# A change to a kernel

A Trainium2 kernel in Tile. Each change is traced through the code before it is run; then its result is given, and at the end why.

## The inputs

From the reference program:

~~~python
D_MODEL = 1024
BATCH = 1
SEQ = 256
DEPTH = 2
GRID_W = 64
CTX_LEN = 256
ATT_HEADS = 8
ATT_HEAD_DIM = 64
ATT_QK_DIM = ATT_HEADS * 2 * ATT_HEAD_DIM
ATT_V_DIM = ATT_HEADS * 2 * ATT_HEAD_DIM
Q_BLOCK = 128
ROPE_BASE = 10000.0
ROPE_PAIRS = ATT_HEAD_DIM // 4
SSD_D_INNER = 2 * D_MODEL
SSD_HEAD_DIM = 64
SSD_HEADS = SSD_D_INNER // SSD_HEAD_DIM
SSD_GROUPS = 8
SSD_STATE = 128
SSD_CONV = 5
SSD_CHUNK = 128
SSD_CONV_DIM = SSD_D_INNER + 2 * SSD_GROUPS * SSD_STATE
D_FF = 4 * D_MODEL
N_BRANCH = 2
N_MOD = 6
IN_DIM = 2 * ATT_QK_DIM + ATT_V_DIM + SSD_D_INNER + SSD_CONV_DIM + 2 * SSD_HEADS + N_BRANCH * D_MODEL
kernel_name = 'hybrid_diffattn_ssd_dit_trunk'
~~~

The reference program's inputs, by name, type and shape:

~~~text
x: float32 [1, 256, 1024]
c: float32 [1, 1024]
ctx: float32 [1, 256, 1024]
c_ctx: float32 [1024]
ada_w: float32 [2, 1024, 6144]
ada_b: float32 [2, 6144]
norm_mix_g: float32 [2, 1024]
w_in: float32 [2, 1024, 11328]
conv_w: float32 [2, 5, 4096]
conv_b: float32 [2, 4096]
dt_bias_f: float32 [2, 32]
dt_bias_b: float32 [2, 32]
a_log_f: float32 [2, 32]
a_log_b: float32 [2, 32]
ssd_d: float32 [2, 32]
ssd_norm_g: float32 [2, 2048]
lambda_q1: float32 [2, 64]
lambda_k1: float32 [2, 64]
lambda_q2: float32 [2, 64]
lambda_k2: float32 [2, 64]
attn_subln_g: float32 [2, 128]
w_attn_o: float32 [2, 1024, 1024]
w_ssd_o: float32 [2, 2048, 1024]
w_out: float32 [2, 1024, 1024]
norm_mlp_g: float32 [2, 1024]
w_mlp1: float32 [2, 1024, 4096]
w_mlp2: float32 [2, 4096, 1024]
final_norm_g: float32 [1024]
~~~

## The kernel

This version passes the check below. Parts that the changes do not touch are left out, as marked.

~~~python
import math
from contextlib import ExitStack
import numpy as np
import concourse.bass as bass
import concourse.tile as tile
from concourse import mybir
from concourse._compat import with_exitstack
F32 = mybir.dt.float32
F32R = mybir.dt.float32r
BF16 = mybir.dt.bfloat16
I32 = mybir.dt.int32
AF = mybir.ActivationFunctionType
ALU = mybir.AluOpType
AX = mybir.AxisListType
PSUM = bass.MemoryType.PSUM
DRAM = bass.MemoryType.DRAM
P = 128
D = 1024
KD = D // P
SEQ = 256
TOK = 512
NT = 4
DEPTH = 2
G = 8
HPG = 4
HD = 64
KF = 4
NV = 8 + 8 + 16 + 160 + 32 + 16 + 1 + 48
VB = 288
@with_exitstack
def trunk(ctx, tc, x_in, c_in, c_col, ada_w, wt, wb, pv, rows, consts, fin_g, out):
    nc = tc.nc
    V, A, PE, GP = nc.vector, nc.scalar, nc.tensor, nc.gpsimd
    pool = lambda name, bufs=1, **kw: ctx.enter_context(tc.tile_pool(name=name, bufs=bufs, **kw))
# ... lines 35 to 38 left out
    dp = pool("dp", space=DRAM)
    pp = pool("pp", bufs=3, space=PSUM)
    pm = pool("pm", bufs=5, space=PSUM)
    onecol = cp.tile([P, 1], F32, name="onecol")
    V.memset(onecol, 1.0)
    cact_d = dp.tile([P, 2, D], F32, name="cact_d")
    modcs = []
    for l in range(DEPTH):
        modcs.append(cp.tile([P, 48, 2], F32, name=f"modc{l}"))
    def S_tile(i, n=TOK):
        return sp.tile([P, n], F32, tag=f"S{i}", name=f"S{i}")
    def raw_tile(src, n):
        raw = wp.tile([P, n], F32, tag="raw", name="raw", bufs=3)
        nc.sync.dma_start(raw, src)
        return raw
    def load_w(src, n=D, split=False):
        raw = raw_tile(src, n)
        hi = wp.tile([P, n], F32R, tag="whi", name="whi", bufs=3)
        A.copy(hi, raw)
        lo = wp.tile([P, n], F32R, tag="wlo", name="wlo", bufs=3)
        m = n // 2 if split else n
        GP.tensor_sub(lo[:, :m], raw[:, :m], hi[:, :m].bitcast(F32))
        if split:
            V.tensor_sub(lo[:, m:], raw[:, m:], hi[:, m:].bitcast(F32))
        return hi, lo
    def mm3(ps, w, xs, cols, first=True, last=True):
        hi, lo = w
        c = slice(*cols)
        nk = len(xs)
        for k, (xh, xl) in enumerate(xs):
            ks = slice(k * P, (k + 1) * P)
            PE.matmul(ps[:, c], lhsT=hi[:, ks], rhs=xh[:, c], start=first and k == 0, stop=False)
            PE.matmul(ps[:, c], lhsT=hi[:, ks], rhs=xl[:, c], start=False, stop=False)
            PE.matmul(ps[:, c], lhsT=lo[:, ks], rhs=xh[:, c], start=False, stop=last and k == nk - 1)
    def rsqrt_small(pl, y, x, shp):
        t = pl.tile(shp, F32, tag="nwt", name="nwt", bufs=2)
        V.tensor_scalar(t.bitcast(I32), x.bitcast(I32), 1, None, op0=ALU.logical_shift_right)
        V.tensor_scalar(y.bitcast(I32), t.bitcast(I32), -1.0, float(0x5F3759DF), op0=ALU.mult, op1=ALU.add)
        V.tensor_scalar(x, x, -0.5, None, op0=ALU.mult)
        for _ in range(3):
            V.tensor_mul(t, y, y)
            V.tensor_mul(t, t, x)
            V.scalar_tensor_tensor(out=y, in0=t, scalar=1.5, in1=y, op0=ALU.add, op1=ALU.mult)
    def rstd_bc(pl, parts, T, scale, eps, table=False):
        nt = T // P
        pss = []
        for t in range(nt):
            pss.append(pm.tile([P, 1], F32, tag="m", name="ps_ss"))
        for i, a in enumerate(parts):
            for t in range(nt):
                PE.matmul(pss[t], lhsT=a[:, t * P:(t + 1) * P], rhs=onecol, start=i == 0, stop=i == len(parts) - 1)
        m = pl.tile([P, nt], F32, tag="nm", name="nm", bufs=2)
        y = pl.tile([P, nt], F32, tag="ny", name="ny", bufs=2)
        for t in range(nt):
            V.tensor_scalar(m[:, t:t + 1], pss[t], scale, eps, op0=ALU.mult, op1=ALU.add)
        if table:
            r = pl.tile([P, nt], F32, tag="nr", name="nr", bufs=2)
            A.activation(r, m, AF.Sqrt)
            V.tensor_scalar(m, m, -0.5, None, op0=ALU.mult)
            V.reciprocal(y, r)
            V.tensor_mul(r, y, y)
            V.tensor_mul(r, r, m)
            V.scalar_tensor_tensor(out=y, in0=r, scalar=1.5, in1=y, op0=ALU.add, op1=ALU.mult)
        else:
            rsqrt_small(pl, y, m, [P, nt])
        pb = pm.tile([P, T], F32, tag="m", name="ps_bc")
        for t in range(nt):
            PE.matmul(pb[:, t * P:(t + 1) * P], lhsT=y[:, t:t + 1].to_broadcast([P, P]), rhs=ident,
                      start=True, stop=True)
        return pb
    def sumsq(pl, accs, src, T, f):
        if f == 0:
            A.activation(accs, src, AF.Square)
            return [accs]
        sq = pl.tile([P, T], F32, tag="sq", name="sq", bufs=2)
        A.activation(sq, src, AF.Square)
        if f == KD - 1:
            return [accs, sq]
        V.tensor_add(accs, accs, sq)
        return [accs]
    def ada(pl, ca, l, tiles, streams, split=(), load=None):
        for f in tiles:
            raw = (load or raw_tile)(ada_w[l, f], D)
            for s in streams:
                jt = "jka" if f in split else "jkv"
                junk = pl.tile([P, D], BF16, tag=jt, name=jt)
                if f in split:
                    pr = pl.tile([P, D], F32, tag="prod", name="prod", bufs=3)
                    GP.tensor_mul(pr, raw, ca[:, s, :])
                    A.activation(junk, pr, AF.Copy, scale=0.5, accum_out=modcs[l][:, f, s:s + 1])
                else:
                    V.tensor_tensor_reduce(out=junk, in0=raw, in1=ca[:, s, :], scale=0.5, scalar=0.0,
                                           op0=ALU.mult, op1=ALU.add, accum_out=modcs[l][:, f, s:s + 1])
    def ada_bias(l, f0, f1, ns):
        V.tensor_tensor(modcs[l][:, f0:f1, 0:ns], modcs[l][:, f0:f1, 0:ns],
                        pvs[l][:, 241 + f0:241 + f1].unsqueeze(2).to_broadcast([P, f1 - f0, ns]), op=ALU.add)
    def h_tiles():
        hs = []
        for k in range(KD):
            hi = hp.tile([P, TOK], F32R, tag=f"hh{k}", name=f"hh{k}")
            lo = hp.tile([P, TOK], F32R, tag=f"hl{k}", name=f"hl{k}")
            hs.append((hi, lo))
        return hs
    def make_h(pl, hs, xs, rb, aff, bof, s, k):
        a, b = s * SEQ, s * SEQ + SEQ
        t = pl.tile([P, SEQ], F32, tag="ht", name="ht", bufs=3)
        V.tensor_mul(t, xs[k][:, a:b], rb)
        V.tensor_scalar(t, t, aff[:, k, s:s + 1], bof[:, k, s:s + 1], op0=ALU.mult, op1=ALU.add)
        hi, lo = hs[k]
        A.copy(hi[:, a:b], t)
        GP.tensor_sub(lo[:, a:b], t, hi[:, a:b].bitcast(F32))
    def affine(l, f0, g0, ns):
        a = npool.tile([P, KD, 2], F32, tag=f"aff{f0}{l}", name=f"aff{f0}{l}")
        V.scalar_tensor_tensor(out=a[:, :, 0:ns], in0=modcs[l][:, f0:f0 + 8, 0:ns], scalar=1.0,
                               in1=pvs[l][:, g0:g0 + 8].unsqueeze(2).to_broadcast([P, KD, ns]), op0=ALU.add, op1=ALU.mult)
        return a
    npool = ctx.enter_context(tc.tile_pool(name="np", bufs=1))
    cst = cp.tile([P, 8 * P + 544], F32, name="cst")
    ident, Um, Lm, SLm, SUm, ones = (cst[:, i * P:(i + 1) * P] for i in range(6))
    Uc, Lc = cst[:, 6 * P + 544:7 * P + 544], cst[:, 7 * P + 544:8 * P + 544]
    cos = cst[:, 6 * P:6 * P + 256]
    sin = cst[:, 6 * P + 256:6 * P + 512]
    ind = cst[:, 6 * P + 512:6 * P + 544]
    pvs = []
    for l in range(DEPTH):
        pvs.append(cp.tile([P, NV], F32, name=f"pv{l}"))
    fing = cp.tile([P, KD], F32, name="fing")
    def load_consts():
        nc.sync.dma_start(cst[:, P:], consts[:, P:])
        nc.sync.dma_start(pvs[1], pv[1])
        nc.sync.dma_start(fing, fin_g)
    def v_mm(psv, toks, k, hi, lo, r, n):
        xh, xl = hs[k]
        for t in toks:
            ts_ = slice(t * P, (t + 1) * P)
            ps = psv[t]
            PE.matmul(ps[:, :n], lhsT=xh[:, ts_], rhs=hi[:, r], start=k == 0, stop=False)
            PE.matmul(ps[:, :n], lhsT=xl[:, ts_], rhs=hi[:, r], start=False, stop=False)
            PE.matmul(ps[:, :n], lhsT=xh[:, ts_], rhs=lo[:, r], start=False, stop=k == KD - 1)
    def v_ps(t):
        return pm.tile([P, TOK], F32, tag="m", name="ps_v")
    t1 = ctx.enter_context(tc.tile_pool(name="t1", bufs=1))
    parts = []
    with tc.tile_pool(name="t0", bufs=1) as t0:
        cact = t0.tile([P, 2, D], F32, name="cact")
        orow = t0.tile([1, P], F32, name="orow")
        V.memset(orow, 1.0)
        crs = []
        for s in range(2):
            cr = t0.tile([1, D], F32, name=f"cr{s}")
            nc.sync.dma_start(cr, c_in[s:s + 1, :])
            crs.append(cr)
        ccol = t0.tile([P, KD, 2], F32, name="ccol")
        nc.sync.dma_start(ccol, c_col)
        def early_raw(l, f):
            raw = t0.tile([P, D], F32, tag="eraw", name="eraw", bufs=11)
            nc.sync.dma_start(raw, ada_w[l, f])
            return raw
        scl, sft, wvs = {}, {}, {}
        scl[0] = early_raw(0, 8)
        xs = []
        for k in range(KD):
            t = S_tile(k)
            nc.sync.dma_start(t, x_in[:, k, :])
            xs.append(t)
        nc.sync.dma_start(ident, consts[:, 0:P])
        nc.sync.dma_start(pvs[0], pv[0])
        for s in range(2):
            for h in range(2):
                hs_ = slice(h * 512, h * 512 + 512)
                pc = pp.tile([P, 512], F32, tag="pp", name="ps_c")
                PE.matmul(pc, lhsT=orow, rhs=crs[s][:, hs_], start=True, stop=True)
                ct = t0.tile([P, 512], F32, tag="ct", name="ct", bufs=2)
                A.activation(ct, pc, AF.Tanh, scale=0.5)
                V.scalar_tensor_tensor(out=cact[:, s, hs_], in0=ct, scalar=1.0, in1=pc, op0=ALU.add, op1=ALU.mult)
        cth = t0.tile([P, KD, 2], F32, name="cth")
        A.activation(cth, ccol, AF.Tanh, scale=0.5)
        V.tensor_scalar(ccol, ccol, 0.5, None, op0=ALU.mult)
        V.scalar_tensor_tensor(out=ccol, in0=cth, scalar=1.0, in1=ccol, op0=ALU.add, op1=ALU.mult)
        for k in range(KD):
            sq = t0.tile([P, TOK], F32, tag="sq", name="sq", bufs=8)
            A.activation(sq, xs[k], AF.Square)
            parts.append(sq)
        def ttr(k):
            for s in range(2):
                junk = t0.tile([P, D], BF16, tag="jkv", name="jkv")
                V.tensor_tensor_reduce(out=junk, in0=scl[k], in1=cact[:, s, :], scale=0.5, scalar=0.0,
                                       op0=ALU.mult, op1=ALU.add, accum_out=modcs[0][:, 8 + k, s:s + 1])
        ttr(0)
        rb = rstd_bc(t0, parts, TOK, 1.0 / D, 1e-6, table=True)
        rbs2 = [rb[:, 0:SEQ], rb[:, SEQ:TOK]]
        ng0, ab0 = pvs[0][:, 0:8], pvs[0][:, 241:257]
        gb = t0.tile([P, KD], F32, name="gb")
        V.scalar_tensor_tensor(out=gb, in0=ab0[:, 8:16], scalar=1.0, in1=ng0, op0=ALU.add, op1=ALU.mult)
        aff1 = npool.tile([P, KD, 2], F32, name="aff0")
        hs = h_tiles()
        def loads(k):
            sft[k] = early_raw(0, k)
            if k:
                scl[k] = early_raw(0, 8 + k)
            w = t0.tile([P, 512], F32, tag="wraw", name="wraw", bufs=8)
            nc.sync.dma_start(w, wb[0, :, k * 512:(k + 1) * 512])
            wvs[k] = w
        def shift(k):
            ps = pp.tile([P, 2], F32, tag="pp", name="ps_ad")
            for q in range(KD):
                PE.matmul(ps, lhsT=sft[k][:, q * P:(q + 1) * P], rhs=ccol[:, q, :], start=q == 0, stop=q == KD - 1)
            V.tensor_scalar(modcs[0][:, k, :], ps, ab0[:, k:k + 1], None, op0=ALU.add)
        for k in range(KD):
            loads(k)
        load_consts()
        nc.sync.dma_start(cact_d, cact)
        v0 = [v_ps(t) for t in range(NT)]
        shift(0)
        for k in range(KD):
            if k:
                ttr(k)
            V.tensor_scalar(aff1[:, k, :], modcs[0][:, 8 + k, :], ng0[:, k:k + 1], gb[:, k:k + 1], op0=ALU.mult, op1=ALU.add)
            for s in range(2):
                make_h(t1, hs, xs, rbs2[s], aff1, modcs[0][:, 0:8, :], s, k)
            hi = wp.tile([P, 512], F32R, tag="whi", name="whi", bufs=3)
            A.copy(hi, wvs[k])
            lo = wp.tile([P, 512], F32R, tag="wlo", name="wlo", bufs=3)
            GP.tensor_sub(lo, wvs[k], hi.bitcast(F32))
            if k + 1 < KD:
                shift(k + 1)
            v_mm(v0, range(NT), k, hi, lo, slice(0, 512), 512)
    x_spill = [x_in[:, k, :] for k in range(KD)]
    for l in range(DEPTH):
        full = l < DEPTH - 1
        T = TOK if full else SEQ
# ... lines 270 to 272 left out
        widx = [0]
        def next_w(split=False):
            i = widx[0]
            widx[0] += 1
            return load_w(wt[l, i], split=split)
        lay = ExitStack()
        lp = lay.enter_context(tc.tile_pool(name=f"lp{l}", bufs=1))
        pvl = pvs[l]
        nmg, nlg, sng = pvl[:, 0:8], pvl[:, 8:16], pvl[:, 16:32]
        cw, cb, dch, subg = pvl[:, 32:192], pvl[:, 192:224], pvl[:, 224:240], pvl[:, 240:241]
        modc = modcs[l]
        def h_ctx():
            for k in range(KD):
                make_h(t1, hs, xs, rbs2[1], aff1, modc[:, 0:8, :], 1, k)
        if l:
            x_spill = []
            for k in range(KD):
                d = dp.tile([P, T], F32, tag=f"xd{k}", name=f"xd{k}")
                nc.sync.dma_start(d, xs[k][:, :T])
                x_spill.append(d)
        ph = ExitStack()
        wk = ph.enter_context(tc.tile_pool(name=f"wk{l}", bufs=1))
        def tmp(tag="th", bufs=2, n=TOK):
            return wk.tile([P, n], F32, tag=tag, name=tag, bufs=bufs)
        rowt = tmp("es", 4)[:, 0:384]
        nc.sync.dma_start(rowt, rows[l])
        lamp = tmp("es", 4)[:, 0:128].rearrange("p (a c) -> p a c", a=2)
        rl = rowt[:, 128:384].rearrange("p (a b c) -> p a b c", a=2, b=2)
        V.tensor_mul(lamp, rl[:, :, 0, :], rl[:, :, 1, :])
        lams = wk.tile([P, 2], F32, name="lams")
        V.tensor_reduce(lams, lamp, axis=AX.X, op=ALU.add)
        A.activation(lams, lams, AF.Exp)
        neglam = wk.tile([P, 1], F32, name="neglam")
        V.scalar_tensor_tensor(out=neglam, in0=lams[:, 1:2], scalar=-lam_init, in1=lams[:, 0:1],
                               op0=ALU.add, op1=ALU.subtract)
        subs = wk.tile([P, 1], F32, name="subs")
        V.tensor_scalar(subs, subg, 1.0 - lam_init, None, op0=ALU.mult)
        u = tmp("rw", 1)[:, :NT * 64].rearrange("p (t h) -> p t h", t=NT)
        vt = [[None, None] for _ in range(NT)]
        def vtile(t, half):
            vt[t][half] = S_tile(2 * t + half)
            return vt[t][half]
        def v_half0(toks_):
            v0 = {t: v_ps(t) for t in toks_}
            for k in range(0, KD, 2):
                hi, lo = load_w(wb[l, :, k * 512:(k + 2) * 512], split=True)
                for i in range(2):
                    v_mm(v0, toks_, k + i, hi, lo, slice(i * 512, i * 512 + 512), 512)
            for t in toks_:
                A.copy(vtile(t, 0), v0[t])
        if l == 0:
            for t in range(NT):
                A.copy(vtile(t, 0), v0[t])
        else:
            v_half0((0, 1))
            h_ctx()
            v_half0((2, 3))
        for j in range(2):
            psv = {t: (pm if t % 2 else pp).tile([P, TOK], F32, tag="m" if t % 2 else "pp", name="ps_v") for t in range(NT)}
            for a, b in ((0, 3), (3, 6), (6, 8)):
                o = KD * 512 + j * KD * VB + a * VB
                hi, lo = load_w(wb[l, :, o:o + (b - a) * VB], n=(b - a) * VB, split=True)
                for k in range(a, b):
                    v_mm(psv, range(NT), k, hi, lo, slice((k - a) * VB, (k - a + 1) * VB), VB)
# ... lines 337 to 343 left out
        def t256(tag, bufs):
            return tmp(tag, bufs)[:, :NT * 64].rearrange("p (t h) -> p t h", t=NT)
# ... lines 346 to 348 left out
        V.scalar_tensor_tensor(out=e, in0=u, scalar=-1.0, in1=u, op0=ALU.mult, op1=ALU.max)
        A.activation(e, e, AF.Exp, scale=-1.0)
        V.tensor_scalar(s2, e, 2.0, None, op0=ALU.add)
# ... lines 352 to 358 left out
        V.tensor_scalar(u, u, 0.0, None, op0=ALU.max)
        V.tensor_scalar(e, e, 2.0, None, op0=ALU.mult)
        V.tensor_mul(dt, dt, e)
        V.tensor_add(dt, dt, u)
        ea = wk.tile([P, 64], F32, name="ea")
# ... lines 364 to 367 left out
        ecs = wk.tile([P, NT, 64], F32, name="ecs")
        wst = wk.tile([P, NT, 64], F32, name="wst")
        cdec = wk.tile([P, NT, 64], F32, name="cdec")
        for dst, mf, mb in ((ecs, Um, Lm), (wst, SLm, SUm), (cdec, ones, ones)):
            ps = pm.tile([P, NT, 64], F32, tag="m", name="ps_cs")
# ... lines 373 to 376 left out
        for d in range(2):
            ps = pm.tile([P, NT, P], F32, tag="m", name="ps_ct")
# ... lines 379 to 383 left out
            csr = wk.tile([P, NT, P], F32R, name=f"csr{d}")
# ... lines 385 to 387 left out
            lt = wk.tile([P, NT, P], F32R, name=f"lt{d}")
# ... lines 389 to 397 left out
        V.tensor_scalar(ecs, ecs, 0.5, None, op0=ALU.mult)
        dt4 = wk.tile([P, NT, 64], F32, name="dt4")
        V.tensor_scalar(dt4, dt, 0.25, None, op0=ALU.mult)
        dch5 = wk.tile([P, 16], F32, name="dch5")
        V.tensor_scalar(dch5, dch, 0.5, None, op0=ALU.mult)
        sng5 = lp.tile([P, 16], F32, name="sng5")
        V.tensor_scalar(sng5, sng, 0.5, None, op0=ALU.mult)
        ssacc = npool.tile([P, TOK], F32, tag="acc", name="ssacc")[:, :T]
        yz_d, att_d = [], []
        def proj(n, split=False, name="ps_p"):
            w = next_w(split)
            ps = pp.tile([P, TOK], F32, tag="pp", name=name)
            mm3(ps, w, hs, (0, n))
            return ps
        def conv_silu(ps, wi, n, tag, bufs):
            ns = n // SEQ
            a = wk.tile([P, TOK], F32, tag=tag, name=tag, bufs=bufs)
# ... lines 415 to 427 left out
        def mixer(g, x2, b2, c2, qts):
            half, hc = g // 4, (g % 4) * P
            s0a = wk.tile([P, 4], F32, tag="s0a", name="s0a", bufs=2)
            ssa = wk.tile([P, 4], F32, tag="ssa", name="ssa", bufs=2)
            osb = wk.tile([P, 4, P], F32, tag="osb", name="osb", bufs=1)
# ... lines 433 to 435 left out
            def span(t):
                return (0, TOK) if t < 2 else (SEQ, SEQ)
            def scores(t):
                koff, nk = span(t)
                es = []
                mx = wk.tile([P, 4], F32, tag="mx", name="mx", bufs=4)
                for c in range(2):
                    ps = pm.tile([P, TOK], F32, tag="m", name="ps_sc")
# ... lines 444 to 460 left out
            def atr(t):
                koff, nk = span(t)
                pt = pm.tile([P, TOK], F32, tag="m", name="ps_at")
                for kt in range(nk // P):
                    PE.transpose(pt[:, kt * P:(kt + 1) * P], ets[t][:, kt * P:(kt + 1) * P], ident)
                aT = tmp("aT", 2)
                A.copy(aT[:, :nk], pt[:, :nk])
                ats[t] = aT
            def pvm(t):
                koff, nk = span(t)
                po = pm.tile([P, P], F32, tag="m", name="ps_o")
                for kt in range(nk // P):
                    PE.matmul(po, lhsT=ats[t][:, kt * P:(kt + 1) * P], rhs=vt[kt + koff // P][half][:, hc:hc + P],
                              start=kt == 0, stop=kt == nk // P - 1)
                A.activation(osb[:, t, :], po, AF.Square, accum_out=ssa[:, t:t + 1])
                A.copy(osb[:, t, :], po)
            def onorm():
                n = slice(0, ntq)
                y = wk.tile([P, 4], F32, tag="ya", name="ya", bufs=2)
                V.scalar_tensor_tensor(out=s0a[:, n], in0=s0a[:, n], scalar=1e-6, in1=s0a[:, n], op0=ALU.mult, op1=ALU.mult)
                V.scalar_tensor_tensor(out=s0a[:, n], in0=ssa[:, n], scalar=1.0 / P, in1=s0a[:, n], op0=ALU.mult, op1=ALU.add)
                rsqrt_small(wk, y[:, n], s0a[:, n], [P, ntq])
                for t in tq:
                    A.activation(osb[:, t, :], osb[:, t, :], AF.Copy, scale=y[:, t:t + 1])
            def oT():
                pt = pm.tile([P, TOK], F32, tag="m", name="ps_oT")
                for t in tq:
                    PE.transpose(pt[:, t * P:(t + 1) * P], osb[:, t, :], ident)
                if g % 2 == 0:
                    att_d.append(dp.tile([P, 2, T], F32, tag=f"att{g // 2}", name=f"att{g // 2}"))
                ao = tmp("yz", 1)
                A.activation(ao[:, :T], pt[:, :T], AF.Copy, scale=subs)
                nc.sync.dma_start(att_d[g // 2][:, g % 2, :], ao[:, :T])
            xtok = wk.tile([P, NT, 2 * P], F32, tag="xtok", name="xtok")
            btok = wk.tile([P, NT, P], F32, tag="btok", name="btok")
# ... lines 496 to 498 left out
            ysb = wk.tile([P, ntq, HPG, HD], F32, tag="ysb", name="ysb")
            y1 = wk.tile([P, 2, T], F32, tag="y1", name="y1")
            def toks():
                for i in range(2):
                    pt = pm.tile([P, NT, P], F32, tag="m", name="ps_xt")
                    for t in range(NT):
                        PE.transpose(pt[:, t, :], x2[i][:, t * P:(t + 1) * P], ident)
                    A.mul(xtok[:, :, i * P:(i + 1) * P], pt, 0.5)
                pt = pm.tile([P, NT, P], F32, tag="m", name="ps_bt")
                for t in range(NT):
                    PE.transpose(pt[:, t, :], b2[:, t * P:(t + 1) * P], ident)
                A.mul(btok, pt, 0.5)
            def xdec(t, d):
                xd = wk.tile([P, HPG, HD], F32, tag="xd", name="xd", bufs=2)
                V.tensor_tensor(xd, xtok[:, t, :].rearrange("p (h e) -> p h e", h=HPG),
                                wst[:, t, hf if d == 0 else hb].unsqueeze(2).to_broadcast([P, HPG, HD]), op=ALU.mult)
                xds[t, d] = xd
            def state(t, d, nxt):
                ps = pm.tile([P, HPG, HD], F32, tag="m", name="ps_st")
                PE.matmul(ps, lhsT=btok[:, t, :], rhs=xds[t, d], start=True, stop=True)
                hh = hf if d == 0 else hb
                if nxt not in Hs:
                    Hs[nxt] = wk.tile([P, 2, HPG, HD] if nxt < 2 else [P, HPG, HD], F32, tag=f"H{nxt}", name=f"H{nxt}")
                H = Hv(nxt, d)
                if t == (2, 3)[d]:
                    A.copy(H, ps)
                else:
                    V.tensor_tensor(H, Hv(t, d), cdec[:, t, hh].unsqueeze(2).to_broadcast([P, HPG, HD]), op=ALU.mult)
                    V.tensor_add(H, H, ps)
            def Hv(t, d):
                return Hs[t][:, d] if t < 2 else Hs[t]
            def rbuild(t):
                for d in range(2):
                    R = wk.tile([P, HPG, P], F32R, tag="R", name="R", bufs=4)
                    for h in range(HPG):
                        GP.tensor_scalar(R[:, h, :], csrs[d][:, t, :].bitcast(F32), ind[:, 4 * g + h:4 * g + h + 1], 1.0,
                                         op0=ALU.mult, op1=ALU.mult)
                    Rs.setdefault(t, []).append(R)
            def cbm(t):
                tk = slice(t * P, (t + 1) * P)
                pcb = pm.tile([P, P], F32, tag="m", name="ps_cb")
                PE.matmul(pcb, lhsT=b2[:, tk], rhs=c2[:, tk], start=True, stop=True)
                cbu = wk.tile([P, P], F32, tag="cbu", name="cbu", bufs=2)
                V.tensor_mul(cbu, pcb, Um)
                cbl = wk.tile([P, P], F32, tag="cbl", name="cbl", bufs=2)
                V.tensor_mul(cbl, pcb, Lm)
                M = wk.tile([P, HPG, P], F32, tag="M", name="M", bufs=2)
# ... lines 546 to 550 left out
            def seg(t):
                E = wk.tile([P, HPG, P], F32, tag="E", name="E", bufs=1)
                pss = []
                for d in range(2):
                    pse = pm.tile([P, HPG, P], F32, tag="m", name="ps_sg")
                    PE.matmul(pse, lhsT=lts[d][:, t, :], rhs=Rs[t][d], start=True, stop=True)
                    pss.append(pse)
                A.copy(E, pss[0])
                V.tensor_tensor(E, E, pss[1], op=ALU.min)
                A.activation(E, E, AF.Exp)
                V.tensor_mul(Ms[t], Ms[t], E)
            def ych(t):
                tk = slice(t * P, (t + 1) * P)
                M = Ms[t]
                py = pm.tile([P, 2, P], F32, tag="m", name="ps_y")
# ... lines 566 to 570 left out
                pz = pm.tile([P, 2, HPG, HD], F32, tag="m", name="ps_z")
# ... lines 572 to 584 left out
            def yout():
                yd = dp.tile([P, 2, T], F32, tag=f"yz{g}", name=f"yz{g}")
                for i in range(2):
                    pt = pm.tile([P, TOK], F32, tag="m", name="ps_yT")
# ... lines 589 to 625 left out
        def step():
            for gen in list(live):
                if next(gen, 0) == 0:
                    live.remove(gen)
        def rope(raw, qk):
# ... lines 631 to 636 left out
            q0 = wk.tile([P, 2, TOK], F32R, tag="q0", name="q0")
            q1 = wk.tile([P, 2, TOK], F32R, tag="q1", name="q1")
            kl = wk.tile([P, TOK], F32R, tag="kl", name="kl")
# ... lines 640 to 648 left out
        def zproj(g):
            z2s[g] = []
            for i in range(2):
                step()
                ps = proj(T)
                t = tmp()
                A.activation(t[:, :T], ps[:, :T], AF.Tanh, scale=0.5)
                z = wk.tile([P, T], F32, tag=f"z2{i}", name=f"z2{i}")
                V.scalar_tensor_tensor(out=z, in0=t[:, :T], scalar=1.0, in1=ps[:, :T], op0=ALU.add, op1=ALU.mult)
                z2s[g].append(z)
        for g in range(G):
# ... lines 660 to 668 left out
            qk = wk.tile([P, 2, TOK], F32, tag="qk", name="qk", bufs=1)
# ... lines 670 to 692 left out
        hpool = late.enter_context(tc.tile_pool(name=f"hpool{l}", bufs=1))
        todo = []
        if full:
            lt_pool = late.enter_context(tc.tile_pool(name="late", bufs=1))
            cact = lt_pool.tile([P, 2, D], F32, name="cact2")
# ... lines 698 to 700 left out
        def late_raw(src, n):
            raw = lt_pool.tile([P, n], F32, tag="araw", name="araw", bufs=2)
            nc.sync.dma_start(raw, src)
            return raw
        def more_ada(n=1):
            for _ in range(min(n, len(todo))):
                al, f, st = todo.pop(0)
                ada(lt_pool, cact, al, (f,), st, load=late_raw)
        gp = ExitStack()
        gpool = gp.enter_context(tc.tile_pool(name=f"gp{l}", bufs=2))
        yp = gp.enter_context(tc.tile_pool(name=f"yp{l}", bufs=1))
        def pair_split(r, dst, scale):
            for i in range(2):
                rv = r[:, i * T:(i + 1) * T]
                if scale is not None:
                    V.tensor_scalar(rv, rv, scale[:, i:i + 1], None, op0=ALU.mult)
                hi, lo = dst(i)
                A.copy(hi, rv)
                (V if i == 0 else GP).tensor_sub(lo, rv, hi.bitcast(F32))
                yield hi, lo
        def big(tag, k):
            hi = yp.tile([P, T], F32R, tag=f"{tag}h{k}", name=f"{tag}h{k}")
            lo = yp.tile([P, T], F32R, tag=f"{tag}l{k}", name=f"{tag}l{k}")
            return hi, lo
        tgs, att, yzs = [], [], []
        for f in range(KD):
            ps = proj(T, not full)
            t = yp.tile([P, T], F32, name=f"gs{f}")
# ... lines 729 to 734 left out
        def yz_load(j):
            r = raw_tile(yz_d[j].rearrange("p a t -> p (a t)"), 2 * T)
            return pair_split(r, lambda i: big("B" if j < 4 else "A", (2 * j + i) % 8), sng5[:, 2 * j:2 * j + 2])
        for f in range(KD):
            w = next_w(not full)
            pa = pp.tile([P, TOK], F32, tag="pp", name="ps_ao")
# ... lines 741 to 750 left out
        for q in range(2):
            for f in range(KD):
                pa = pp.tile([P, TOK], F32, tag="pp", name="ps_so")
                mm3(pa, next_w(not full), yzs[8 * q:8 * q + 8], (0, T))
                t = gpool.tile([P, T], F32, tag="gt", name="gt")
# ... lines 756 to 771 left out
        mod2h = lp.tile([P, KD, ns], F32, name="mod2h")
# ... lines 773 to 775 left out
        xs = []
# ... lines 777 to 780 left out
        hs = h_tiles()
        w0 = widx[0]
        def resid(pl, s, gate, xs_in, tag, ss, after=None):
            a, b = s * SEQ, s * SEQ + SEQ
            acc = pl.tile([P, SEQ], F32, tag=f"ac{s}", name=f"ac{s}")
            parts = None
            for f in range(KD):
                w = next_w(True)
                ps = pp.tile([P, TOK], F32, tag="pp", name=tag)
# ... lines 790 to 805 left out
        mp = ml.enter_context(tc.tile_pool(name=f"mp{l}", bufs=1))
        for q in range(KF):
            rs = []
            pss = {}
            nsplit = 3 if q == 0 and full else 0
            w0 = widx[0]
            for j in range(nsplit):
                pss[j] = pp.tile([P, TOK], F32, tag="pp", name="ps_h")
                mm3(pss[j], next_w(True), hs, (0, SEQ))
                for k in ((), (0, 1, 2, 3), (4, 5, 6, 7))[j]:
                    make_h(t1, hs, xs, rb2[1], aff2, modc[:, 24:32, :], 1, k)
            widx[0] = w0
            for j in range(8):
                if j < nsplit:
                    ps = pss[j]
                    mm3(ps, next_w(True), hs, (SEQ, TOK))
                else:
                    ps = proj(T, not full)
                r = mp.tile([P, T], F32, tag="r", name="r", bufs=3)
                V.tensor_scalar(r, ps[:, :T], 0.0, None, op0=ALU.max)
                V.tensor_mul(r, r, ps[:, :T])
                hi = mp.tile([P, TOK], F32R, tag=f"rh{j}", name=f"rh{j}", bufs=2)
                lo = mp.tile([P, TOK], F32R, tag=f"rl{j}", name=f"rl{j}", bufs=2)
                A.copy(hi[:, :T], r)
                V.tensor_sub(lo[:, :T], r, hi[:, :T].bitcast(F32))
                rs.append((hi, lo))
                if (3 <= j if q == 0 else j < 7):
                    more_ada()
            if q < KF - 1:
                for f in range(KD):
                    w = next_w(not full)
                    ps = pp.tile([P, TOK], F32, tag="pp", name="ps_m2")
                    mm3(ps, w, rs, (0, T))
                    for s, a, b in segs:
                        V.scalar_tensor_tensor(out=xs[f][:, a:b], in0=ps[:, a:b], scalar=modc[:, 40 + f, s:s + 1],
                                               in1=xs[f][:, a:b], op0=ALU.mult, op1=ALU.add)
                    more_ada()
            else:
                if full:
                    ada_bias(1, 0, 16, 2)
                    ada_bias(1, 16, 48, 1)
                    aff1 = affine(1, 8, 0, 2)
                    hs = h_tiles()
                w0 = widx[0]
                rbs2 = []
                for s in range(ns):
                    widx[0] = w0
                    rbs2.append(resid(hpool, s, modc[:, 40:48, :], rs, "ps_m2", False,
                                      (lambda k: make_h(t1, hs, xs, rbs2[0], aff1, modcs[1][:, 0:8, :], 0, k)) if s else None))
        ml.close()
        late.close()
        if not full:
            for f in range(KD):
                V.tensor_mul(xs[f], xs[f], rbs2[0])
                A.activation(xs[f], xs[f], AF.Copy, scale=fing[:, f:f + 1])
                nc.sync.dma_start(out[:, f, :], xs[f])
        lay.close()
def _tiles(w):
    kt, n = w.shape[0] // P, w.shape[1] // P
    return w.reshape(kt, P, n, P).transpose(2, 1, 0, 3)
def _layout(inp):
    f = lambda a: np.ascontiguousarray(np.asarray(a))
    inp = {k: np.asarray(v) for k, v in inp.items()}
    cols = lambda a: a.reshape(-1, P).T
    arr = {}
    xc = np.concatenate([inp["x"][0], inp["ctx"][0]], 0)
    arr["x_in"] = f(xc.T.reshape(KD, P, TOK).transpose(1, 0, 2))
    arr["c_in"] = f(np.stack([inp["c"][0], inp["c_ctx"]]))
    arr["c_col"] = f(np.stack([inp["c"][0], inp["c_ctx"]]).reshape(2, KD, P).transpose(2, 1, 0))
    aw = f(inp["ada_w"].transpose(0, 2, 1).reshape(DEPTH, 48, P, D))
    aw[0, 0:8] = _tiles(inp["ada_w"][0][:, 0:D]).reshape(KD, P, D)
    arr["ada_w"] = aw
    wts, wbs, pvs, rws = [], [], [], []
    for l in range(DEPTH):
        wi = inp["w_in"][l]
        sec = lambda o, n: _tiles(wi[:, o:o + n])
        q, k, z = sec(0, 1024), sec(1024, 1024), sec(3072, 2048)
        x, b, c = sec(5120, 2048), sec(7168, 1024), sec(8192, 1024)
        ga, gs = sec(9280, 1024), sec(10304, 1024)
        ao = _tiles(inp["w_attn_o"][l])
        so = _tiles(inp["w_ssd_o"][l]).reshape(8, P, 2, 8, P).transpose(0, 2, 1, 3, 4)
        wo = _tiles(inp["w_out"][l])
        m1 = _tiles(inp["w_mlp1"][l])
        m2 = _tiles(inp["w_mlp2"][l]).reshape(8, P, KF, 8, P).transpose(2, 0, 1, 3, 4)
        t = []
        for g in range(G):
# ... lines 892 to 897 left out
        for i in range(KF):
            t += list(m1[8 * i:8 * i + 8]) + list(m2[i])
        wts.append(np.stack(t).reshape(len(t), P, D))
        v = wi[:, 2048:3072]
        dv = np.concatenate([wi[:, 9216:9280], v[:, 512:]], 1)
        wbs.append(np.concatenate([v[:, :512].reshape(KD, P, 512).transpose(1, 0, 2).reshape(P, KD * 512),
                                   dv.reshape(KD, P, 2, VB).transpose(1, 2, 0, 3).reshape(P, 2 * KD * VB)], 1))
        cw = inp["conv_w"][l].T.reshape(32, P, 5).transpose(1, 0, 2).reshape(P, 160)
        pvs.append(np.concatenate([
            cols(inp["norm_mix_g"][l]), cols(inp["norm_mlp_g"][l]), cols(inp["ssd_norm_g"][l]), cw,
            cols(inp["conv_b"][l]), cols(np.repeat(inp["ssd_d"][l], HD)), cols(inp["attn_subln_g"][l]),
            cols(inp["ada_b"][l])], 1))
        rw = np.concatenate([inp["dt_bias_f"][l], inp["dt_bias_b"][l], inp["a_log_f"][l], inp["a_log_b"][l],
                             inp["lambda_q1"][l], inp["lambda_k1"][l], inp["lambda_q2"][l], inp["lambda_k2"][l]])
        rws.append(np.broadcast_to(rw, (P, 384)))
    arr["wt"], arr["wb"], arr["pv"], arr["rows"] = f(np.stack(wts)), f(np.stack(wbs)), f(np.stack(pvs)), f(np.stack(rws))
    i = np.arange(P)
    r, cidx = i[:, None], i[None, :]
    masks = [r == cidx, r <= cidx, r >= cidx, r > cidx, r < cidx, r >= 0 * cidx]
    tok = np.arange(SEQ)
    inv = np.float32(10000.0) ** (-np.arange(16, dtype=np.float32) / 16)
    ang = np.concatenate([(tok // 64).astype(np.float32)[:, None] * inv, (tok % 64).astype(np.float32)[:, None] * inv], 1)
    cs, sn = np.cos(ang).T, np.sin(ang).T
    arr["consts"] = f(np.concatenate([m.astype(np.float32) for m in masks]
                                     + [np.tile(cs, (4, 1)), np.concatenate([-sn, sn, -sn, sn], 0), np.tile(np.eye(32), (4, 1))]
                                     + [masks[1] * 1.0 - (r < HD), masks[2] * 1.0 - (r >= HD)], 1).astype(np.float32))
    arr["fin_g"] = f(cols(inp["final_norm_g"]))
    return arr
_ORDER = ["x_in", "c_in", "c_col", "ada_w", "wt", "wb", "pv", "rows", "consts", "fin_g"]
def kernel(**inputs):
    import concourse.bacc as bacc
    from concourse.bass_utils import run_bass_kernel_spmd
    arr = _layout(inputs)
    nc = bacc.Bacc("TRN2", target_bir_lowering=False, num_devices=1)
    args = [nc.dram_tensor(n, arr[n].shape, mybir.dt.from_np(arr[n].dtype), kind="ExternalInput").ap() for n in _ORDER]
    out = nc.dram_tensor("out", (P, KD, SEQ), F32, kind="ExternalOutput").ap()
    with tile.TileContext(nc) as tc:
        trunk(tc, *args, out)
    r = run_bass_kernel_spmd(nc, [arr], core_ids=[0])
    o = r.results[0]["out"]
    return np.ascontiguousarray(o.transpose(1, 0, 2).reshape(D, SEQ).T)[None]
~~~

## The check

Each version is built for the chip and then run in the instruction-level simulator with its race detector on. The run must end, and the outputs must be finite and agree with the reference within bounds. A version can fail by a data race, a semaphore race, a deadlock, NaN or inf, wrong values, a read of memory that it has not written, or a refusal by the build. The simulator fills memory that was never written with NaN and refuses most reads of bytes that still belong to an earlier tile. Tile gives a tile its slot at its first write; tiles of one tag take their slots in the order in which the code first writes them, while other ready work may be reordered; a deadlock over slots is found when the kernel is built.

## Change 1, to the kernel above

~~~diff
--- before.py
+++ after.py
@@ -27,6 +27,11 @@
 KF = 4
 NV = 8 + 8 + 16 + 160 + 32 + 16 + 1 + 48
 VB = 288
+EARLY = (0, 1, 2, 8, "c", 3, 5, "x", "x", 6, 9, -1, 10, -2, 7, 11, -3, 4, -4, 12, -5, 13, -6, 14, -7, 15, -8)
+POOLF = ((6, 0), (6, 1), (7, 0), (7, 1), (13, 1), (15, 1))
+HDVE = ()
+LATER = (((6, 0), (9, 1), (10, 0), (10, 1)), ((6, 1), (11, 0), (11, 1)), ((-6, 0), (7, 0), (4, 0), (4, 1)),
+         ((-6, 1), (7, 1), (12, 0), (12, 1)), ((-7, 0), (13, 1), (13, 0)), ((-7, 1), (-13, 1), (14, 0), (14, 1)), ((15, 0), (15, 1), (-15, 1)), ())
 @with_exitstack
 def trunk(ctx, tc, x_in, c_in, c_col, ada_w, wt, wb, pv, rows, consts, fin_g, out):
     nc = tc.nc
@@ -79,7 +84,8 @@
             V.tensor_mul(t, y, y)
             V.tensor_mul(t, t, x)
             V.scalar_tensor_tensor(out=y, in0=t, scalar=1.5, in1=y, op0=ALU.add, op1=ALU.mult)
-    def rstd_bc(pl, parts, T, scale, eps, table=False):
+    last_y = [None]
+    def rstd_bc(pl, parts, T, scale, eps, table=False, mid=None):
         nt = T // P
         pss = []
         for t in range(nt):
@@ -87,6 +93,8 @@
         for i, a in enumerate(parts):
             for t in range(nt):
                 PE.matmul(pss[t], lhsT=a[:, t * P:(t + 1) * P], rhs=onecol, start=i == 0, stop=i == len(parts) - 1)
+        if mid:
+            mid()
         m = pl.tile([P, nt], F32, tag="nm", name="nm", bufs=2)
         y = pl.tile([P, nt], F32, tag="ny", name="ny", bufs=2)
         for t in range(nt):
@@ -98,7 +106,7 @@
             V.reciprocal(y, r)
             V.tensor_mul(r, y, y)
             V.tensor_mul(r, r, m)
-            V.scalar_tensor_tensor(out=y, in0=r, scalar=1.5, in1=y, op0=ALU.add, op1=ALU.mult)
+            last_y[0] = V.scalar_tensor_tensor(out=y, in0=r, scalar=1.5, in1=y, op0=ALU.add, op1=ALU.mult)
         else:
             rsqrt_small(pl, y, m, [P, nt])
         pb = pm.tile([P, T], F32, tag="m", name="ps_bc")
@@ -139,14 +147,20 @@
             lo = hp.tile([P, TOK], F32R, tag=f"hl{k}", name=f"hl{k}")
             hs.append((hi, lo))
         return hs
+    def norm_h(hs, xs, rb, sc, bi, s, k, dve=False):
+        a, b = s * SEQ, s * SEQ + SEQ
+        hi, lo = hs[k]
+        t = t1.tile([P, SEQ], F32, tag="ht", name="ht", bufs=3)
+        V.scalar_tensor_tensor(out=t, in0=xs[k][:, a:b], scalar=sc, in1=rb, op0=ALU.mult, op1=ALU.mult)
+        if dve:
+            A.activation(hi[:, a:b], t, AF.Identity, bias=bi)
+            V.scalar_tensor_tensor(out=lo[:, a:b], in0=t, scalar=bi, in1=hi[:, a:b].bitcast(F32), op0=ALU.add, op1=ALU.subtract)
+        else:
+            A.activation(t, t, AF.Identity, bias=bi)
+            A.copy(hi[:, a:b], t)
+            GP.tensor_sub(lo[:, a:b], t, hi[:, a:b].bitcast(F32))
     def make_h(pl, hs, xs, rb, aff, bof, s, k):
-        a, b = s * SEQ, s * SEQ + SEQ
-        t = pl.tile([P, SEQ], F32, tag="ht", name="ht", bufs=3)
-        V.tensor_mul(t, xs[k][:, a:b], rb)
-        V.tensor_scalar(t, t, aff[:, k, s:s + 1], bof[:, k, s:s + 1], op0=ALU.mult, op1=ALU.add)
-        hi, lo = hs[k]
-        A.copy(hi[:, a:b], t)
-        GP.tensor_sub(lo[:, a:b], t, hi[:, a:b].bitcast(F32))
+        norm_h(hs, xs, rb, aff[:, k, s:s + 1], bof[:, k, s:s + 1], s, k)
     def affine(l, f0, g0, ns):
         a = npool.tile([P, KD, 2], F32, tag=f"aff{f0}{l}", name=f"aff{f0}{l}")
         V.scalar_tensor_tensor(out=a[:, :, 0:ns], in0=modcs[l][:, f0:f0 + 8, 0:ns], scalar=1.0,
@@ -178,7 +192,7 @@
     def v_ps(t):
         return pm.tile([P, TOK], F32, tag="m", name="ps_v")
     t1 = ctx.enter_context(tc.tile_pool(name="t1", bufs=1))
-    parts = []
+    first = len(nc.cur_bb.bb.instructions)
     with tc.tile_pool(name="t0", bufs=1) as t0:
         cact = t0.tile([P, 2, D], F32, name="cact")
         orow = t0.tile([1, P], F32, name="orow")
@@ -190,79 +204,142 @@
             crs.append(cr)
         ccol = t0.tile([P, KD, 2], F32, name="ccol")
         nc.sync.dma_start(ccol, c_col)
-        def early_raw(l, f):
-            raw = t0.tile([P, D], F32, tag="eraw", name="eraw", bufs=11)
-            nc.sync.dma_start(raw, ada_w[l, f])
-            return raw
-        scl, sft, wvs = {}, {}, {}
-        scl[0] = early_raw(0, 8)
+        aws, wvs = {}, {}
+        def early(f):
+            aws[f] = t0.tile([P, D], F32, tag="eraw", name="eraw", bufs=10)
+            nc.sync.dma_start(aws[f], ada_w[0, f])
+        def early_w(k):
+            wvs[k] = t0.tile([P, 512], F32, tag="wraw", name="wraw", bufs=6)
+            nc.sync.dma_start(wvs[k], wb[0, :, k * 512:(k + 1) * 512])
         xs = []
-        for k in range(KD):
-            t = S_tile(k)
-            nc.sync.dma_start(t, x_in[:, k, :])
-            xs.append(t)
-        nc.sync.dma_start(ident, consts[:, 0:P])
-        nc.sync.dma_start(pvs[0], pv[0])
+        for i in EARLY:
+            if i == "x":
+                for k in range(len(xs), len(xs) + 4):
+                    t = S_tile(k)
+                    nc.sync.dma_start(t, x_in[:, k, :])
+                    xs.append(t)
+            elif i == "c":
+                nc.sync.dma_start(ident, consts[:, 0:P])
+                nc.sync.dma_start(pvs[0], pv[0])
+            elif i < 0:
+                early_w(-1 - i)
+            else:
+                early(i)
+        ro = t0.tile([1, P], F32R, name="ro")
+        A.copy(ro, orow)
+        cth = t0.tile([P, KD, 2], F32, name="cth")
+        pcs = []
         for s in range(2):
             for h in range(2):
                 hs_ = slice(h * 512, h * 512 + 512)
-                pc = pp.tile([P, 512], F32, tag="pp", name="ps_c")
-                PE.matmul(pc, lhsT=orow, rhs=crs[s][:, hs_], start=True, stop=True)
-                ct = t0.tile([P, 512], F32, tag="ct", name="ct", bufs=2)
-                A.activation(ct, pc, AF.Tanh, scale=0.5)
-                V.scalar_tensor_tensor(out=cact[:, s, hs_], in0=ct, scalar=1.0, in1=pc, op0=ALU.add, op1=ALU.mult)
-        cth = t0.tile([P, KD, 2], F32, name="cth")
-        A.activation(cth, ccol, AF.Tanh, scale=0.5)
-        V.tensor_scalar(ccol, ccol, 0.5, None, op0=ALU.mult)
-        V.scalar_tensor_tensor(out=ccol, in0=cth, scalar=1.0, in1=ccol, op0=ALU.add, op1=ALU.mult)
-        for k in range(KD):
-            sq = t0.tile([P, TOK], F32, tag="sq", name="sq", bufs=8)
-            A.activation(sq, xs[k], AF.Square)
-            parts.append(sq)
-        def ttr(k):
-            for s in range(2):
-                junk = t0.tile([P, D], BF16, tag="jkv", name="jkv")
-                V.tensor_tensor_reduce(out=junk, in0=scl[k], in1=cact[:, s, :], scale=0.5, scalar=0.0,
-                                       op0=ALU.mult, op1=ALU.add, accum_out=modcs[0][:, 8 + k, s:s + 1])
-        ttr(0)
-        rb = rstd_bc(t0, parts, TOK, 1.0 / D, 1e-6, table=True)
-        rbs2 = [rb[:, 0:SEQ], rb[:, SEQ:TOK]]
+                ch = t0.tile([1, 512], F32R, tag="ch", name="ch", bufs=2)
+                A.copy(ch, crs[s][:, hs_])
+                cl = t0.tile([1, 512], F32R, tag="cl", name="cl", bufs=2)
+                V.tensor_sub(cl, crs[s][:, hs_], ch.bitcast(F32))
+                pc = pm.tile([P, 512], F32, tag="m", name="ps_c")
+                PE.matmul(pc, lhsT=ro, rhs=ch, start=True, stop=False)
+                PE.matmul(pc, lhsT=ro, rhs=cl, start=False, stop=True)
+                pcs.append((s, hs_, pc))
+                if s == 0 and h == 1:
+                    A.activation(cth, ccol, AF.Tanh, scale=0.5)
+                    V.tensor_scalar(ccol, ccol, 0.5, None, op0=ALU.mult)
+                    V.scalar_tensor_tensor(out=ccol, in0=cth, scalar=1.0, in1=ccol, op0=ALU.add, op1=ALU.mult)
+        def cact_bc(i):
+            s, hs_, pc = pcs[i]
+            ct = t0.tile([P, 512], F32, tag="ct", name="ct", bufs=2)
+            A.activation(ct, pc, AF.Tanh, scale=0.5)
+            V.scalar_tensor_tensor(out=cact[:, s, hs_], in0=ct, scalar=1.0, in1=pc, op0=ALU.add, op1=ALU.mult)
+        am, prods = {}, {}
+        def am_tile(f):
+            if f not in am:
+                am[f] = t0.tile([P, 2], F32, name=f"am{f}")
+            return am[f]
+        def ttr(f, s):
+            junk = t0.tile([P, D], BF16, tag="jkv", name="jkv")
+            V.tensor_tensor_reduce(out=junk, in0=aws[f], in1=cact[:, s, :], scale=0.5, scalar=0.0,
+                                   op0=ALU.mult, op1=ALU.add, accum_out=am_tile(f)[:, s:s + 1])
+        def prod(f, s):
+            prods[f, s] = t0.tile([P, D], F32, tag="prod", name="prod", bufs=3)
+            GP.tensor_mul(prods[f, s], aws[f], cact[:, s, :])
+        def pacc(f, s):
+            junk = t0.tile([P, D], BF16, tag="jka", name="jka")
+            A.activation(junk, prods[f, s], AF.Copy, scale=0.5, accum_out=am_tile(f)[:, s:s + 1])
+        def fix(f):
+            m = am[f]
+            if f < KD:
+                V.tensor_scalar(m, m, ab0[:, f:f + 1], None, op0=ALU.add)
+            else:
+                V.tensor_scalar(m, m, ng0[:, f - KD:f - KD + 1], gb[:, f - KD:f - KD + 1], op0=ALU.mult, op1=ALU.add)
+        pa = pp.tile([2, 512], F32, tag="pp", name="ps_ad")
+        def shifts(q0, q1):
+            for q in range(q0, q1):
+                PE.matmul(pa, lhsT=ccol[:, q, :], rhs=aws[q // 2][:, (q % 2) * 512:(q % 2) * 512 + 512],
+                          start=q == 0, stop=q == KD - 1)
+        acc = t0.tile([P, TOK], F32, name="acc0")
+        def square(k):
+            if k == 0:
+                A.activation(acc, xs[0], AF.Square)
+            else:
+                sq = t0.tile([P, TOK], F32, tag="sq", name="sq", bufs=3)
+                A.activation(sq, xs[k], AF.Square)
+                V.tensor_add(acc, acc, sq)
+        cact_bc(0)
+        cact_bc(1)
+        cact_bc(2)
+        cact_bc(3)
+        shifts(0, KD)
+        ttr(8, 0)
+        prod(5, 0)
+        ttr(8, 1)
+        prod(5, 1)
+        for k in range(4):
+            square(k)
+        sh = t0.tile([2, 512], F32, name="sh")
+        A.copy(sh, pa)
         ng0, ab0 = pvs[0][:, 0:8], pvs[0][:, 241:257]
         gb = t0.tile([P, KD], F32, name="gb")
         V.scalar_tensor_tensor(out=gb, in0=ab0[:, 8:16], scalar=1.0, in1=ng0, op0=ALU.add, op1=ALU.mult)
-        aff1 = npool.tile([P, KD, 2], F32, name="aff0")
+        fix(8)
+        for k in range(4, KD):
+            square(k)
+        for f in range(4):
+            pt = pm.tile([P, 2], F32, tag="m", name="ps_at")
+            PE.transpose(pt, sh[:, f * P:(f + 1) * P], ident[0:2, 0:2])
+            V.tensor_scalar(am_tile(f), pt, ab0[:, f:f + 1], None, op0=ALU.add)
+        rb = rstd_bc(t0, [acc], TOK, 1.0 / D, 1e-6, table=True)
+        rbs2 = [rb[:, 0:SEQ], rb[:, SEQ:TOK]]
+        pacc(5, 0)
+        pacc(5, 1)
+        ttr(9, 0)
+        fix(5)
         hs = h_tiles()
-        def loads(k):
-            sft[k] = early_raw(0, k)
-            if k:
-                scl[k] = early_raw(0, 8 + k)
-            w = t0.tile([P, 512], F32, tag="wraw", name="wraw", bufs=8)
-            nc.sync.dma_start(w, wb[0, :, k * 512:(k + 1) * 512])
-            wvs[k] = w
-        def shift(k):
-            ps = pp.tile([P, 2], F32, tag="pp", name="ps_ad")
-            for q in range(KD):
-                PE.matmul(ps, lhsT=sft[k][:, q * P:(q + 1) * P], rhs=ccol[:, q, :], start=q == 0, stop=q == KD - 1)
-            V.tensor_scalar(modcs[0][:, k, :], ps, ab0[:, k:k + 1], None, op0=ALU.add)
+        v0 = [v_ps(t) for t in range(NT)]
         for k in range(KD):
-            loads(k)
-        load_consts()
-        nc.sync.dma_start(cact_d, cact)
-        v0 = [v_ps(t) for t in range(NT)]
-        shift(0)
-        for k in range(KD):
-            if k:
-                ttr(k)
-            V.tensor_scalar(aff1[:, k, :], modcs[0][:, 8 + k, :], ng0[:, k:k + 1], gb[:, k:k + 1], op0=ALU.mult, op1=ALU.add)
-            for s in range(2):
-                make_h(t1, hs, xs, rbs2[s], aff1, modcs[0][:, 0:8, :], s, k)
             hi = wp.tile([P, 512], F32R, tag="whi", name="whi", bufs=3)
             A.copy(hi, wvs[k])
             lo = wp.tile([P, 512], F32R, tag="wlo", name="wlo", bufs=3)
             GP.tensor_sub(lo, wvs[k], hi.bitcast(F32))
-            if k + 1 < KD:
-                shift(k + 1)
+            for s in range(2):
+                norm_h(hs, xs, rbs2[s], am[8 + k][:, s:s + 1], am[k][:, s:s + 1], s, k, dve=(k, s) in HDVE)
             v_mm(v0, range(NT), k, hi, lo, slice(0, 512), 512)
+            for f, s in LATER[k]:
+                if f < 0:
+                    pacc(-f, s)
+                elif (f, s) in POOLF:
+                    prod(f, s)
+                else:
+                    ttr(f, s)
+                if s == 1 and (f < 0 or (f, s) not in POOLF):
+                    fix(abs(f))
+        startup = nc.cur_bb.bb.instructions[first:]
+        load_consts()
+        nc.sync.dma_start(cact_d, cact)
+    prev = {}
+    for i in startup:
+        if i.engine in prev:
+            tc.add_manual_dep(i, prev[i.engine], mybir.DependencyInfo(mybir.DependencyClass.NoSync, mybir.DependencyReason.DATA),
+                              reason="order")
+        prev[i.engine] = i.name
     x_spill = [x_in[:, k, :] for k in range(KD)]
     for l in range(DEPTH):
         full = l < DEPTH - 1
@@ -873,7 +950,7 @@
     arr["c_in"] = f(np.stack([inp["c"][0], inp["c_ctx"]]))
     arr["c_col"] = f(np.stack([inp["c"][0], inp["c_ctx"]]).reshape(2, KD, P).transpose(2, 1, 0))
     aw = f(inp["ada_w"].transpose(0, 2, 1).reshape(DEPTH, 48, P, D))
-    aw[0, 0:8] = _tiles(inp["ada_w"][0][:, 0:D]).reshape(KD, P, D)
+    aw[0, 0:4] = inp["ada_w"][0][:, 0:512].reshape(4, 2, P, 512).transpose(0, 2, 1, 3).reshape(4, P, D)
     arr["ada_w"] = aw
     wts, wbs, pvs, rws = [], [], [], []
     for l in range(DEPTH):
~~~

### Trace

1. The diff, hunk by hunk.
 - Constants `EARLY`, `POOLF`, `HDVE`, `LATER` are added: load order and modulation schedule.
 - `rstd_bc` gains `mid` and stores `last_y[0]`.
 - `norm_h` is added and `make_h` delegates to it; tag `ht` in `t1`, 3 slots of 1 KiB.
 - The startup block is rewritten. `eraw` goes 11 to 10 slots, `wraw` 8 to 6, `sq` 8 to 3. New SBUF tiles are `ro`, `ch`, `cl`, `prod` (3), `jka`, `acc0`, `sh` and `am{f}` of shape [P, 2]. `ps_c` moves to `pm`; `ps_ad` becomes [2, 512] in `pp`.
 - The modulation for layer 0, f = 0..15, goes to `am[f]` instead of `modcs[0]`.
 - Manual NoSync edges chain every startup instruction behind the previous one on its engine.
 - `_layout` stores `aw[0, 0:4]` as four [P, 1024] blocks.

2. Layout against `shifts`. `reshape(4, 2, P, 512).transpose(0, 2, 1, 3)` puts input row (2i+a)·128+p at block i, partition p, columns a·512 onwards. The matmul reads `aws[q // 2][:, (q % 2) * 512:...]` with `ccol[:, q, :]`, so q = 0, 3 and 7 meet rows 0.., 384.. and 896... The output is [2, 512] fp32, one 2 KiB bank, with `start` at q = 0 only. `aw[0, 4:8]` keeps the transposed form that `ttr` and `prod` need. Consistent.

3. Do the `eraw` loads stall in a cycle? The order is 0,1,2,8,3,5,6,9,10,7, which fills ten slots, then 11,4,12,13,14,15. Six releases are needed: tiles 0..3 are freed by `shifts(0, KD)`, 8 by `ttr(8, 1)`, 5 by `prod(5, 1)`. Those six wait only on loads placed before 11. No cycle.

4. `wraw`: w0..w5 fill six slots. w6 (entry -7) waits for `A.copy(hi, wvs[0])` and its Pool subtract in trip 0. Ahead of these come `pacc(5, ·)`, squares and `rstd_bc`, none of which needs load 15 or w7. w7 waits for trip 1, which follows `LATER[0]` with tiles 6, 9, 10, all loaded early. No cycle.

5. `prod`, three slots, written in order (5,0),(5,1),(6,0),(6,1),(7,0),(7,1),(13,1),(15,1). The fourth needs `pacc(5, 0)`, the fifth `pacc(5, 1)`, the sixth `pacc(6, 0)` from `LATER[2]`, the seventh `pacc(6, 1)` from `LATER[3]`, the eighth `pacc(7, 0)` from `LATER[4]`. Each release is written before the tile needing it, so the chains do not close a loop.

6. PSUM: four `ps_c` tiles in `pm` are evacuated by `cact_bc`. Then come four small `ps_at`, four `ps_ss` and `ps_bc`; finally `pb` plus four `v0` tiles use exactly five slots. `pa` takes one `pp` slot. `pa` is accumulated alone in its bank and copied after q = 7.

7. Operands. Pool's `prod` reads `aws` and `cact`, both SBUF, which closes the rule in the Trainium skill's PSUM page that GpSimd cannot access PSUM. In `norm_h`, `scalar_tensor_tensor` has `xs` in SBUF and `rb` in PSUM: one tensor input from PSUM, the limit that same page gives. The transposes read `sh[:, f*P:...]` on 2 partitions with `ident[0:2, 0:2]`, and `A.copy(sh, pa)` fills all of `sh` first.

8. Space, since the startup pool grows. `t0` per partition: 16960 (cact, orow, crs, ccol) + 40960 + 12288 + 512 + 64 + 8192 (ch, cl) + 4096 (ct) + about 512 (am) + 2048 + 12288 (prod) + 2048 + 2048 + 6144 (sq) + 2048 + about 224 = 110432. The printed outer tags give cp 9472, S 16384, raw/whi/wlo 36864, hh/hl 32768 at one buffer, np about 2250, ht 3072. The sum is about 211242 against about 208 KiB, so it fits narrowly. Lines 35 to 38, which open some of these pools, are left out, so the total is conditional on their buffer counts.

9. Who writes `am` before each trip reads it? Trip k reads `am[8 + k][:, s:s + 1]` as scale and `am[k][:, s:s + 1]` as bias for s = 0 and 1; `LATER[k]` runs only after `v_mm` of trip k.
 - k = 0: `am[8]` has both `ttr` and `fix(8)`; `am[0]` comes from the transposes. Good.
 - k = 1: `ttr(9, 0)` came before the loop; (9,1) and `fix(9)` are in `LATER[0]`. Good.
 - k = 2: 10 is finished in `LATER[0]`. k = 3: 11 in `LATER[1]`. Good.
 - k = 4: 4 is finished in `LATER[2]`, 12 in `LATER[3]`. Good.

10. k = 5 needs `am[13]`, both columns, fixed. What does `LATER[4]` hold? It is `((-7, 0), (13, 1), (13, 0))`. (13,1) is in `POOLF`, so it calls `prod(13, 1)`, which writes only the `prod` tile. (13,0) is a `ttr`, writing `am[13][:, 0:1]`; with s = 0 the condition `if s == 1 and ...` skips `fix`. The accumulation `pacc(13, 1)` and `fix(13)` belong to `(-13, 1)`, in `LATER[5]`, after trip 5's `norm_h`.

11. Is there another writer of `am[13]`? Only `ttr`, `pacc`, `fix` and the f < 4 transpose loop write `am`. So when trip 5 reaches s = 1, `scalar=am[13][:, 1:2]` has no writer in the code so far. Can scheduling move the later `pacc` ahead? Dependencies follow program order: the later write is a write after that read, and it waits for it. The VectorE chain also holds `fix(13)` behind trip 5. Every schedule reads the unwritten column.

12. Does that column hold old data by chance? `am13` has its own name and default tag with one buffer in `t0`, the first pool of its kind on that space, and only column 0 was written. The column therefore holds the simulator's NaN fill.

13. A second fault in the same trip: for s = 0 the scale is the raw accumulated value, without `ng0` and `gb`, since `fix(13)` has not run. Alone that would give finite wrong values.

14. Remaining trips. k = 6: 14 is done in `LATER[5]`, 6 in `LATER[3]`. k = 7: `LATER[6]` runs `ttr(15, 0)`, `prod(15, 1)`, then `pacc(15, 1)` and `fix(15)`, all before trip 7; `am[7]` is finished by `(-7, 1)` in `LATER[5]`. Only 13 is one trip late.

15. Weighing. No slot cycle is found, operands are legal, and space appears to fit. The certain fault, on every schedule, is the read of `am[13][:, 1:2]` in trip 5 before any instruction has written it. The unfixed s = 0 scale ranks behind it. The forecast is a read of never-written memory, with a NaN report as the nearest alternative label.

Verdict before the run: it reads memory that it has not written, or goes out of bounds (chance of passing: 3 in 100).

### Result

The version read memory that it had not written, or went out of bounds.

~~~text
RuntimeError: Attempt to read data for sbuf tensor am13_508 (id: 151) accessed memory that's uninitialized
~~~

## Trying a fix

Steps 10 to 12 found it: the message's `am13_508` is `am[13]`, whose column 1 trip 5 reads before `pacc(13, 1)`. The repair must put `(-13, 1)` after both `(13, 1)` and `(13, 0)` in `LATER[4]`, which also cures step 13's missing `fix(13)`.

~~~diff
--- before.py
+++ after.py
@@ -32,5 +32,5 @@
 HDVE = ()
 LATER = (((6, 0), (9, 1), (10, 0), (10, 1)), ((6, 1), (11, 0), (11, 1)), ((-6, 0), (7, 0), (4, 0), (4, 1)),
-         ((-6, 1), (7, 1), (12, 0), (12, 1)), ((-7, 0), (13, 1), (13, 0)), ((-7, 1), (-13, 1), (14, 0), (14, 1)), ((15, 0), (15, 1), (-15, 1)), ())
+         ((-6, 1), (7, 1), (12, 0), (12, 1)), ((-7, 0), (13, 1), (13, 0), (-13, 1)), ((-7, 1), (14, 0), (14, 1)), ((15, 0), (15, 1), (-15, 1)), ())
 @with_exitstack
 def trunk(ctx, tc, x_in, c_in, c_col, ada_w, wt, wb, pv, rows, consts, fin_g, out):
~~~

`pacc(13, 1)` now fills column 1 and `fix(13)` corrects both columns before trip 5; every other pair is finished before its trip. No tile is added. The seventh `prod` tile still waits only for `pacc(6, 1)`, the eighth for `pacc(7, 0)`, and `pacc(13, 1)` follows its own product, so no slot cycle appears. The remaining risk is a wrong value or race beyond trip 5 that the stop hid, perhaps in left-out lines. Chance of passing: 92 in 100.

The patched version passed the check.

The run confirms that the patch cures the fault; the patched version was not run on a chip. It gives up the trip between `prod(13, 1)` and `pacc(13, 1)`: the chained ScalarE work of trip 5 now stands behind Pool's product. "The repair must put" is too strong: `(13, 1)` could instead leave `POOLF` and follow `(13, 0)`, with `(-13, 1)` dropped.

## Why change 1 failed

The deciding rule comes from the code: both columns of `am[8 + k]` and `am[k]` must be written and fixed before trip k, since `LATER[k]` runs behind that trip's `norm_h`. Before the change, `ttr(k)` and the `aff1` step preceded `make_h` in the same trip (for k = 0, `ttr(0)` ran before the loop). A chip would be harmed as well: the failing version uses whatever bytes lie in column 1 as the scale (not run).

The trace in hindsight. The forecast before the change's run was right, and steps 9 to 11 decided it. Because that run reached the read, the build found no slot deadlock and space sufficed, which settles the doubts of steps 3 to 5 and of step 8, whose total rested on buffer counts in left-out lines. The second fault, in step 13, is absent from the patched version, where `fix(13)` runs in `LATER[4]`; no run shows its effect alone.

To carry over. When a table splits a product and its accumulation across loop trips, list for each trip the entry that finally writes each column it reads, and check that this entry comes before the read in program order. Here, where `LATER[k]` runs behind the reads of trip k, that means in an earlier trip or ahead of the loop.
